# Two transformer layers with linear, Fourier and softmax mixing and gated FFNs

A Trainium2 kernel in Tile, and a series of changes to it. Each change is traced through the code, then its result is given.

Weights arrive by DMA in units of 16 slots, and each half unit is split into a float32r part `hi` by the scalar engine and a remainder `lo` by the vector engine; activations are kept as operand blocks of 512 columns that hold the same two parts for 256 tokens. `stat` keeps weights stationary and accumulates features by tokens, while `mov` keeps activations stationary and accumulates tokens by features. The helpers `parts`, `tiled`, `pairs` and `unpaired` define the column order of the blocks, of the streamed operand and of the PSUM banks. Five banks from `pacc` and three from `pax` hold the results, and generators queued with `side` run the norms, decays, scores and attention between weight halves. The framework derives every semaphore from the tiles that each instruction reads and writes.

## The inputs

The reference program's inputs, by name, type and shape:

~~~text
x: float32 [1, 256, 2048]
mix_norm_g: float32 [2, 2048]
w_in_even: float32 [1, 2048, 4128]
gate_up_fwd: float32 [1, 16, 512]
gate_bias_fwd: float32 [1, 512]
gate_up_bwd: float32 [1, 16, 512]
gate_bias_bwd: float32 [1, 512]
gla_norm_g: float32 [1, 256]
w_out_even: float32 [1, 2048, 2048]
w_qkv_odd: float32 [1, 2048, 6144]
q_norm_g: float32 [1, 128]
k_norm_g: float32 [1, 128]
rel_bias: float32 [32, 16]
w_out_odd: float32 [1, 2048, 2048]
ffn_norm_g: float32 [2, 2048]
w_gate: float32 [2, 2048, 5632]
w_up: float32 [2, 2048, 5632]
conv_w: float32 [2, 3, 5632]
conv_b: float32 [2, 5632]
w_down: float32 [2, 5632, 2048]
~~~

## The kernel

This version passes the check below.

~~~python
import numpy as np
import concourse.bass as bass
import concourse.tile as tile
from concourse import mybir
F32 = mybir.dt.float32
F32R = mybir.dt.float32r
I32 = mybir.dt.int32
U8 = mybir.dt.uint8
AF = mybir.ActivationFunctionType
ALU = mybir.AluOpType
AX = mybir.AxisListType
P = 128
D = 2048
T = 256
KT = D // P
FF = 5632
FT = FF // P
HEADS = 4
LEVELS = (64, 32, 16, 8, 4, 2, 1)
EPS = 1e-6
SLOT = 128
HALF = 8 * SLOT
UNIT = 16 * SLOT
CHUNK = 4
C_MIX = 0
C_FFN = 32
C_GLA = 64
C_QN = 66
C_KN = 67
N_PAR = 68
def chunks(ks, n=CHUNK):
    ks = list(ks)
    return [ks[i : i + n] for i in range(0, len(ks), n)]
def stat_groups(mat, n_out, ks, first=4, fine=0):
    ks = list(ks)
    out = [(mat, list(range(first)), chunks(ks[:fine], 1) + chunks(ks[fine:]))]
    for j in range(first, n_out):
        out.append((mat, [j], [ks]))
    return out
Q0 = stat_groups("q0", 4, range(KT), fine=KT)
K0 = stat_groups("k0", 4, range(KT), 1)
G0 = stat_groups("g0", 8, range(KT), 1)
O0 = stat_groups("o0", KT, range(KT))
U = [stat_groups(f"u{i}", 2 * FT, range(KT)) for i in range(2)]
DN = [stat_groups(f"d{i}", KT, range(FT)) for i in range(2)]
O1 = stat_groups("o1", KT, range(KT))
def slots_of(groups):
    return [(m, k, j) for m, js, ch in groups for c in ch for j in js for k in c]
def slots_of_block(mat, b):
    return [(mat, k, 4 * b + j) for k in range(KT) for j in range(4)]
def stream_slots():
    s = slots_of(Q0)
    s += [("z0", k, 0) for k in range(4)]
    s += slots_of(K0)
    for m in ("a0", "v0"):
        for b in range(2):
            s += slots_of_block(m, b)
    s += slots_of(G0) + slots_of(O0) + slots_of(U[0]) + slots_of(DN[0])
    for b in range(4):
        for m in ("q1", "k1", "v1"):
            s += slots_of_block(m, b)
    s += slots_of(O1) + slots_of(U[1]) + slots_of(DN[1])
    return s
class Stream:
    AHEAD = 2
    def __init__(self, k, src):
        self.k, self.src = k, src
        self.slots = stream_slots()
        self.at = 0
        self.halves = -(-len(self.slots) // 16) * 2
        self.raws = []
        self.ready = []
    def load_next(self):
        k, u = self.k, len(self.raws)
        raw = k.praw.tile([P, UNIT], F32, tag="raw", name=f"raw{u}")
        cuts = [0, 4, 8, 16] if u == 0 else [0, 8, 16] if u < 4 else [0, 16]
        for a, b in zip(cuts, cuts[1:]):
            if u < 4:
                k.load_x(4 * u + a // 4, 4 * u + b // 4)
            c = slice(a * SLOT, b * SLOT)
            k.nc.sync.dma_start(raw[:, c], self.src[u, :, c])
        self.raws.append(raw)
    def split_next(self):
        k, n = self.k, len(self.ready)
        while len(self.raws) < min(n // 2 + 3, self.halves // 2):
            self.load_next()
        part = self.raws[n // 2][:, (n % 2) * HALF : (n % 2 + 1) * HALF]
        hi = k.phl.tile([P, HALF], F32R, tag="hi", name=f"hi{n}")
        lo = k.plo.tile([P, HALF], F32R, tag="lo", name=f"lo{n}")
        step = HALF // 2 if n == 0 else HALF
        for a in range(0, HALF, step):
            c = slice(a, a + step)
            k.nc.scalar.copy(hi[:, c], part[:, c])
            k.nc.vector.tensor_sub(lo[:, c], part[:, c], hi[:, c])
        self.ready.append((hi, lo))
    def take(self, mat, kk, j, n=1):
        assert self.slots[self.at] == (mat, kk, j), (self.slots[self.at], mat, kk, j)
        half, off = divmod(self.at, 8)
        assert off + n <= 8
        if off == 0 and half > 0:
            self.k.side_step()
        while len(self.ready) < min(half + 1 + self.AHEAD, self.halves):
            self.split_next()
        hi, lo = self.ready[half]
        self.at += n
        s = slice(off * SLOT, (off + n) * SLOT)
        return hi[:, s], lo[:, s]
class Kern:
    def __init__(self, tc, I, out):
        self.tc, self.nc, self.I, self.out = tc, tc.nc, I, out
        self.lanes = [[], []]
        self.done = set()
        self.uid = 0
    def name(self, s):
        self.uid += 1
        return f"{s}_{self.uid}"
    def tmp(self, tag, cols=T, rows=P):
        bufs = 1 if tag in ("zT", "rq", "sqacc", "rbc") else 2
        return self.ptmp.tile([rows, cols], F32, tag=tag, name=self.name(tag), bufs=bufs)
    def small(self, tag, n, dt=F32):
        t = self.psm.tile([P, 16], dt, tag=tag, name=self.name(tag))
        return t[:, :n]
    def bank(self):
        return self.pax.tile([P, 512], F32, tag="ax", name=self.name("ax"))
    def accbank(self):
        return self.pacc.tile([P, 512], F32, tag="acc", name=self.name("acc"))
    def side_step(self):
        for lane in self.lanes:
            while lane:
                try:
                    next(lane[0])
                    break
                except StopIteration:
                    lane.pop(0)
    def side(self, steps, lane=0):
        self.lanes[lane].append(steps)
    def until(self, what):
        while what not in self.done:
            self.side_step()
    def drain(self):
        while any(self.lanes):
            self.side_step()
    def load_x(self, a, b):
        self.nc.sync.dma_start(self.hT[:, a:b], self.I["x"][:, a:b])
    def role(self, *ids, dt=F32):
        for i in ids:
            self.pages[i] = self.ppg.tile(
                [P, 2048], dt, tag=f"page{i}", name=self.name(f"page{i}")
            )
    def pg(self, i):
        return self.pages[i]
    def opnd(self, pages, k, new=False):
        if new and k % 4 == 0:
            self.role(pages[k // 4], dt=F32R)
        return self.pages[pages[k // 4]][:, (k % 4) * 512 : (k % 4 + 1) * 512]
    def parts(self, x):
        v = x.rearrange("p (a z c) -> p z a c", a=2, z=2)
        return v[:, 0], v[:, 1]
    def tiled(self, x):
        return x.rearrange("p (a c) -> p a c", a=2)
    def pairs(self, x):
        return x.rearrange("p (a c) -> p c a", a=2)
    def unpaired(self, x):
        return x.rearrange("p (c a) -> p a c", a=2)
    def split_into(self, dst, src):
        hi, lo = self.parts(dst)
        self.nc.scalar.copy(hi, self.tiled(src))
        self.nc.vector.tensor_sub(lo, self.tiled(src), hi)
    def rsqrt(self, v, n):
        nc = self.nc
        s = self.small("rs_s", n, I32)
        w = self.small("rs_w", n)
        y = self.small("rs_y", n)
        nc.vector.tensor_scalar(
            out=s, in0=v.bitcast(I32), scalar1=1, scalar2=None, op0=ALU.logical_shift_right
        )
        nc.vector.tensor_scalar(
            out=y.bitcast(I32), in0=s, scalar1=-1.0, scalar2=float(0x5F3759DF),
            op0=ALU.mult, op1=ALU.add,
        )
        for _ in range(3):
            nc.vector.tensor_mul(w, y, y)
            nc.vector.scalar_tensor_tensor(
                out=w, in0=w, scalar=-0.5, in1=v, op0=ALU.mult, op1=ALU.mult
            )
            nc.vector.scalar_tensor_tensor(
                out=y, in0=w, scalar=1.5, in1=y, op0=ALU.add, op1=ALU.mult
            )
        return y
    def norm_tile(self, j, gcol, stats=True):
        nc, h = self.nc, self.hT[:, j]
        g = self.par[:, gcol + j : gcol + j + 1]
        x = self.opnd((0, 1, 2, 3), j, True)
        hi, lo = self.parts(x)
        nc.scalar.activation(hi, self.tiled(h), AF.Copy, scale=g)
        nc.vector.scalar_tensor_tensor(
            out=lo, in0=self.tiled(h), scalar=g, in1=hi, op0=ALU.mult, op1=ALU.subtract
        )
        if stats:
            self.square_tile(j, nc.vector)
    def square_tile(self, j, eng):
        nc, h = self.nc, self.hT[:, j]
        if j == 0:
            self.acc = self.tmp("sqacc")
            nc.scalar.activation(self.acc, h, AF.Square)
        else:
            sq = self.tmp("sq")
            nc.scalar.activation(sq, h, AF.Square)
            eng.tensor_add(self.acc, self.acc, sq)
    def norm_stats(self, bcast=True, q=False):
        nc = self.nc
        self.rbc = self.rtok = None
        yield
        yield
        ps = self.bank()
        for t in range(2):
            nc.tensor.matmul(
                ps[:, t : t + 1], self.acc[:, t * P : (t + 1) * P], self.one, start=True, stop=True
            )
        ms = self.small("ms", 2)
        nc.vector.tensor_scalar(
            out=ms, in0=ps[:, 0:2], scalar1=1.0 / D, scalar2=EPS, op0=ALU.mult, op1=ALU.add
        )
        y = self.rsqrt(ms, 2)
        r = self.small("rtok", 2)
        nc.vector.tensor_copy(r, y)
        self.rtok = r
        yield
        yield
        yield
        if bcast:
            ps = self.bank()
            self.spread(ps, r)
            self.rbc = self.tmp("rbc")
            nc.scalar.copy(self.rbc, ps[:, 0:T])
            if q:
                self.rq = self.tmp("rq")
                nc.vector.tensor_scalar(
                    out=self.rq, in0=self.rbc, scalar1=P ** -0.5, scalar2=None, op0=ALU.mult
                )
    def spread(self, ps, r):
        for t in range(2):
            self.nc.tensor.matmul(
                ps[:, t * P : (t + 1) * P], r[:, t : t + 1].to_broadcast([P, P]), self.ident,
                start=True, stop=True,
            )
    def stat(self, groups, operand, evac):
        nc, late = self.nc, []
        def flush():
            for what in late:
                what()
            late.clear()
        def lower(ps, lo, x, last):
            return lambda: nc.tensor.matmul(
                ps[:, 0:T], lo, self.pairs(x)[:, 0:P], start=False, stop=last
            )
        for mat, js, ch in groups:
            ps = {j: self.accbank() for j in js}
            k0, k1 = ch[0][0], ch[-1][-1]
            for c in ch:
                for j in js:
                    for k in c:
                        if self.st.at % 16 == 0:
                            flush()
                        hi, lo = self.st.take(mat, k, j)
                        x = operand(k)
                        nc.tensor.matmul(ps[j], hi, self.pairs(x), start=k == k0, stop=False)
                        late.append(lower(ps[j], lo, x, k == k1))
                    if c is ch[-1]:
                        late.append(lambda j=j, b=ps[j]: evac(j, b))
        flush()
    def mov(self, mat, b, operand):
        nc = self.nc
        ps = [self.accbank(), self.accbank()]
        for k in range(KT):
            hi, lo = (self.pairs(w) for w in self.st.take(mat, k, 4 * b, 4))
            x = operand(k)
            for t in range(2):
                xh = x[:, t * T : t * T + P]
                xl = x[:, t * T + P : (t + 1) * T]
                nc.tensor.matmul(ps[t], xh, hi, start=k == 0, stop=False)
                nc.tensor.matmul(ps[t], xh, lo, start=False, stop=False)
                nc.tensor.matmul(ps[t], xl, hi, start=False, stop=k == KT - 1)
        return [self.unpaired(x) for x in ps]
    def join(self, ps, tag="t1", rows=P):
        t = self.tmp(tag)
        v = self.tiled(t[0:rows])
        self.nc.scalar.copy(v, self.unpaired(ps[0:rows, T:512]))
        self.nc.vector.tensor_add(v, self.unpaired(ps[0:rows, 0:T]), v)
        return t
    def consts(self):
        nc, I = self.nc, self.I
        self.par = self.pc.tile([P, N_PAR], F32, name="par")
        nc.scalar.dma_start(self.par, I["par"])
        self.one = self.pc.tile([P, 1], F32, name="one")
        nc.vector.memset(self.one, 1.0)
        warm = self.pc.tile([P, 1], F32, name="warm")
        nc.scalar.activation(warm, self.one, AF.Exp)
        idle = self.tmp("t1")
        nc.vector.memset(idle, 0.0)
        ps = self.bank()
        for _ in range(4):
            nc.tensor.matmul(ps[:, 0:T], idle[:, 0:P], idle, start=True, stop=True)
        self.gq = self.pc.tile([P, 1], F32, name="gq")
        nc.vector.tensor_scalar(
            out=self.gq, in0=self.par[:, C_QN : C_QN + 1], scalar1=P ** -0.5, scalar2=None,
            op0=ALU.mult,
        )
    def late_consts(self):
        nc, I = self.nc, self.I
        self.role(4, 5, 6, 7, 8, 9, 10, 11, 12, 13)
        yield
        self.tri = self.pc.tile([P, 3, P], F32, name="tri")
        nc.sync.dma_start(self.tri, I["tri"])
        self.ident = self.tri[:, 2]
        nc.sync.dma_start(self.pg(10)[0:33, 0:1024], I["gates"])
        yield
        for j in range(KT // 2):
            self.square_tile(j, nc.gpsimd)
        yield
        for j in range(KT // 2, KT):
            self.square_tile(j, nc.gpsimd)
        yield
        self.lev = self.pc.tile([P, len(LEVELS), P], U8, name="lev")
        lev = self.pg(9)[:, 0 : len(LEVELS) * P].rearrange("p (n t) -> p n t", t=P)
        nc.sync.dma_start(lev, I["lev"])
        nc.gpsimd.tensor_copy(self.lev, lev)
        yield
        nc.sync.dma_start(self.pg(8)[:, 0:1024], I["dft"])
        self.conv = self.pc.tile([P, 2, FT, 4], F32, name="conv")
        nc.sync.dma_start(self.conv, I["conv"])
        yield
    def mixer0(self):
        nc = self.nc
        normed = []
        def xu(k):
            while len(normed) < min(KT, k + 2 if k < 4 else 4 * (k // 4) + 8):
                self.norm_tile(len(normed), C_MIX, stats=False)
                normed.append(0)
            return self.opnd((0, 1, 2, 3), k)
        view = lambda i: self.pg(i).rearrange("p (a c) -> p a c", a=2)
        mixed = (9, 14, 5, 4)
        queries = []
        def evac_q(j, ps):
            queries.append((j, ps))
        def evac_k(j, ps):
            t = self.join(ps)
            nc.vector.tensor_mul(self.qk()[:, 1, j], t, self.rbc)
        gates = []
        def evac_g(j, ps):
            gates.append((j, ps))
            if len(gates) == 4:
                self.until("gla")
            if "gla" in self.done:
                flush()
        def flush():
            for j, ps in gates:
                t = self.join(ps)
                nc.vector.tensor_mul(t, t, self.rbc)
                sg = self.tmp("c")
                nc.scalar.activation(sg, t, AF.Silu)
                t = self.tmp("t2")
                nc.vector.tensor_mul(t, self.og()[:, j], sg)
                self.split_into(self.opnd(mixed, 8 + j, True), t)
            gates.clear()
        self.side(self.norm_stats(q=True))
        self.stat(Q0, xu, evac_q)
        ps = self.accbank()
        for s in range(4):
            hi, lo = self.st.take("z0", s, 0)
            for i in range(4):
                k, c = 4 * s + i, slice(32 * i, 32 * i + 32)
                x = self.pairs(xu(k))
                nc.tensor.matmul(ps[0:32], hi[:, c], x, start=k == 0, stop=False)
                nc.tensor.matmul(
                    ps[0:32, 0:T], lo[:, c], x[:, 0:P], start=False, stop=k == KT - 1
                )
        self.drain()
        for j, q in queries:
            t = self.join(q)
            nc.vector.tensor_mul(self.qk()[:, 0, j], t, self.rq)
        zT = self.tmp("zT")
        nc.vector.memset(zT[32:33], 1.0)
        t = self.join(ps, rows=32)
        nc.vector.tensor_mul(zT[0:32], t[0:32], self.rbc[0:32])
        self.side(self.log_decay(zT))
        self.stat(K0, xu, evac_k)
        self.side(self.gla_levels())
        for m, i in (("a0", 12), ("v0", 11)):
            for b in range(2):
                ps = self.mov(m, b, xu)
                for t in range(2):
                    nc.scalar.activation(
                        self.tiled(view(i)[:, t, 512 * b : 512 * b + 512]), ps[t], AF.Copy,
                        scale=self.rtok[:, t : t + 1],
                    )
            if m == "a0":
                self.side(self.fnet(view(12), mixed), 1)
        self.side(self.gla_out(view(11)))
        self.stat(G0, xu, evac_g)
        self.until("gla")
        flush()
        self.until("fnet")
        self.stat(O0, lambda k: self.opnd(mixed, k), self.residual(C_FFN))
        self.side(self.norm_stats())
        self.side(self.bias_rows())
    def qk(self):
        return self.pg(4).rearrange("p (a h t) -> p a h t", a=2, h=HEADS)
    def og(self):
        return self.pg(13).rearrange("p (j t) -> p j t", j=8)
    def log_decay(self, zT):
        nc = self.nc
        G = self.pg(10)
        la = self.pg(6).rearrange("p (t c) -> p t c", t=2)
        e = self.pg(7).rearrange("p (t c) -> p t c", t=2)
        yield
        yield
        for t in range(2):
            for d in range(2):
                ps = self.bank()
                c = slice(512 * d, 512 * d + 512)
                nc.tensor.matmul(
                    ps, zT[0:33, t * P : (t + 1) * P], G[0:33, c], start=True, stop=True
                )
                nc.scalar.activation(e[:, t, c], ps, AF.Abs)
                nc.scalar.activation(e[:, t, c], e[:, t, c], AF.Exp, scale=-1.0)
                nc.scalar.activation(e[:, t, c], e[:, t, c], AF.Ln, bias=1.0)
                nc.vector.scalar_tensor_tensor(
                    out=la[:, t, c], in0=ps, scalar=0.0, in1=e[:, t, c],
                    op0=ALU.min, op1=ALU.subtract,
                )
                yield
        yield
        bc = self.pg(5).rearrange("p (d h t) -> p d h t", d=2, h=HEADS)
        for t in range(2):
            for d in range(2):
                ps = self.bank()
                for h in range(HEADS):
                    nc.tensor.matmul(
                        ps[:, h * P : (h + 1) * P],
                        la[:, t, 512 * d + h * P : 512 * d + (h + 1) * P], self.tri[:, d],
                        start=True, stop=True,
                    )
                nc.scalar.copy(
                    bc[:, d, :, t * P : (t + 1) * P], ps.rearrange("p (h t) -> p h t", h=HEADS)
                )
                yield
    def gla_levels(self):
        nc, qk = self.nc, self.qk()
        at = self.pg(10).rearrange("p (s h t) -> p s h t", s=2, h=HEADS)
        bc = self.pg(5).rearrange("p (d h t) -> p d h t", d=2, h=HEADS)
        def scores(x, s, t):
            ps = self.bank()
            for h in range(HEADS):
                nc.tensor.matmul(
                    ps[:, h * P : (h + 1) * P], x[:, 1, h, s * P : (s + 1) * P],
                    x[:, 0, h, t * P : (t + 1) * P], start=True, stop=True,
                )
            return ps.rearrange("p (h t) -> p h t", h=HEADS)
        yield
        yield
        for t in range(2):
            ps = scores(qk, t, t)
            nc.scalar.activation(at[:, t, :, t * P : (t + 1) * P], ps, AF.Copy, scale=2.0)
            yield
        def decays(n, w):
            dp = self.pg(6 + n % 2)
            x = dp.rearrange("p (a h t) -> p a h t", a=2, h=HEADS)
            m = HEADS * (T // (2 * w))
            c = self.pg(5).rearrange("p (d m u t) -> p d m u t", d=2, m=m, u=2)
            dx = dp.rearrange("p (a m u t) -> p a m u t", a=2, m=m, u=2)
            mid_f = c[:, 0, :, 0, w - 1 : w].to_broadcast([P, m, w])
            mid_b = c[:, 1, :, 1, 0:1].to_broadcast([P, m, w])
            nc.vector.tensor_sub(dx[:, 1, :, 0], mid_f, c[:, 0, :, 0])
            nc.vector.tensor_sub(dx[:, 1, :, 1], mid_b, c[:, 1, :, 1])
            if w == P:
                nc.scalar.activation(dx[:, 0, :, 1], c[:, 0, :, 1], AF.Exp, scale=1.0 / 16)
                nc.scalar.activation(dx[:, 0, :, 0], c[:, 1, :, 0], AF.Exp, scale=1.0 / 16)
            else:
                nc.vector.tensor_sub(dx[:, 0, :, 1], c[:, 0, :, 1], mid_f)
                nc.vector.tensor_sub(dx[:, 0, :, 0], c[:, 1, :, 0], mid_b)
                nc.scalar.activation(x[:, 0], x[:, 0], AF.Exp, scale=1.0 / 16)
            nc.scalar.activation(x[:, 1], x[:, 1], AF.Exp, scale=1.0 / 16)
            return x
        def score_level(n, w, x):
            for t in range(2):
                if w == P:
                    ps = scores(x, t, 1 - t)
                    nc.scalar.copy(at[:, t, :, (1 - t) * P : (2 - t) * P], ps)
                else:
                    ps = scores(x, t, t)
                    nc.vector.copy_predicated(
                        at[:, t, :, t * P : (t + 1) * P],
                        self.lev[:, n - 1].unsqueeze(1).to_broadcast([P, HEADS, P]), ps,
                    )
        last = None
        for n, w in enumerate((P,) + LEVELS):
            x = decays(n, w)
            yield
            if last:
                score_level(*last)
            yield
            nc.vector.tensor_mul(x[:, 0], x[:, 0], qk[:, 0])
            nc.vector.tensor_mul(x[:, 1], x[:, 1], qk[:, 1])
            last = (n, w, x)
            yield
        yield
        score_level(*last)
        yield
    def gla_out(self, v):
        nc = self.nc
        at = self.pg(10).rearrange("p (s h t) -> p s h t", s=2, h=HEADS)
        og = self.og()
        ms = self.small("ms", 8)
        for h in range(HEADS):
            for u in range(2):
                ps = self.bank()
                for s in range(2):
                    nc.tensor.matmul(
                        ps[:, 0:T], v[:, s, h * T + u * P : h * T + (u + 1) * P], at[:, s, h],
                        start=s == 0, stop=s == 1,
                    )
                nc.scalar.activation(
                    og[:, 2 * h + u], ps[:, 0:T], AF.Copy,
                    scale=self.par[:, C_GLA + u : C_GLA + u + 1],
                )
                sq = self.tmp("t2")
                nc.scalar.activation(sq, ps[:, 0:T], AF.Square)
                if u == 0:
                    sq0 = sq
            nc.vector.tensor_add(sq, sq, sq0)
            yield
            ps = self.bank()
            for t in range(2):
                nc.tensor.matmul(
                    ps[:, t : t + 1], sq[:, t * P : (t + 1) * P], self.one, start=True, stop=True
                )
            nc.vector.tensor_scalar(
                out=ms[:, 2 * h : 2 * h + 2], in0=ps[:, 0:2], scalar1=1.0 / T, scalar2=EPS,
                op0=ALU.mult, op1=ALU.add,
            )
        r = self.rsqrt(ms, 8)
        yield
        for h in range(HEADS):
            ps = self.bank()
            self.spread(ps, r[:, 2 * h : 2 * h + 2])
            for u in range(2):
                j = 2 * h + u
                nc.vector.tensor_mul(og[:, j], og[:, j], ps[:, 0:T])
            yield
        self.done.add("gla")
    def fnet(self, a, mixed):
        nc = self.nc
        w = self.pg(8)
        cs = w[:, 0:512].rearrange("p (s c) -> p s c", s=2)
        cd = w[:, 512:768].rearrange("p (s c) -> p s c", s=2)
        sd = w[:, 768:1024].rearrange("p (s c) -> p s c", s=2)
        alt = self.tmp("sq").rearrange("p (s c) -> p s c", s=2)
        nc.vector.memset(alt, 0.0)
        for s in range(2):
            d = w[:, 1024 + 512 * s : 1536 + 512 * s]
            nc.vector.tensor_sub(d, a[:, s, 0::2], a[:, s, 1::2])
            nc.vector.tensor_reduce(
                out=alt[:, s, 0:P:32], in_=d.rearrange("p (g c) -> p g c", g=4),
                op=ALU.add, axis=AX.X,
            )
        yield
        yield
        ps = self.bank()
        for s in range(2):
            nc.tensor.matmul(ps[:, 0:129], alt[:, s], cs[:, s, 0:129], start=s == 0, stop=s == 1)
        half = self.tmp("rq")
        nc.scalar.activation(half[:, 0:129], ps[:, 0:129], AF.Copy, scale=1.0 / T)
        for grp in range(4):
            u = w[:, 1024 + 512 * (grp % 2) : 1536 + 512 * (grp % 2)]
            u = u.rearrange("p (i c) -> p i c", i=2)
            for i in range(2):
                ps = self.bank()
                for s in range(2):
                    nc.tensor.matmul(
                        ps[:, 0:T], a[:, s, grp * T + i * P : grp * T + (i + 1) * P], cs[:, s],
                        start=s == 0, stop=s == 1,
                    )
                nc.scalar.copy(u[:, i], ps[:, 0:T])
            yield
            yield
            ps = self.bank()
            for i in range(2):
                nc.tensor.matmul(
                    ps[:, 0:129], cd[:, i], u[:, i, 0:129], start=i == 0, stop=i == 1
                )
            for i in range(2):
                nc.tensor.matmul(
                    ps[:, 256:383], sd[:, i], u[:, i, 129:256], start=i == 0, stop=i == 1
                )
            even, odd = ps[:, 1:128], self.tmp("c")[:, 0:127]
            nc.scalar.copy(odd, ps[:, 256:383])
            for o in range(2):
                f = self.tmp("gr")
                one, two = f[:, 1:128], f[:, T - 1 : P : -1]
                if o:
                    one, two = two, one
                nc.vector.tensor_sub(one, even, odd)
                nc.vector.tensor_add(two, even, odd)
                nc.scalar.copy(f[:, 0:T:P], ps[:, 0:T:P])
                if o:
                    row = half[32 * grp : 32 * grp + 1]
                    nc.scalar.copy(f[0:1, 0:129], row[:, 0:129])
                    nc.scalar.copy(f[0:1, T - 1 : P : -1], row[:, 1:128])
                self.split_into(self.opnd(mixed, 2 * grp + o, True), f)
            yield
        self.done.add("fnet")
    def residual(self, gcol):
        nc = self.nc
        def evac(j, ps):
            h = self.hT[:, j]
            v = self.tiled(h)
            nc.vector.tensor_add(v, self.unpaired(ps[:, 0:T]), v)
            nc.vector.tensor_add(v, self.unpaired(ps[:, T:512]), v)
            if gcol is None:
                nc.scalar.dma_start(self.out[j], h)
            else:
                self.norm_tile(j, gcol)
        return evac
    def ffn(self, layer, gcol):
        nc = self.nc
        xu = lambda k: self.opnd((0, 1, 2, 3), k)
        hidden = lambda k, new=False: self.opnd(tuple(range(4, 15)), k, new)
        gates = {}
        def evac(j, ps):
            f, up = divmod(j, 2)
            if not up:
                w = lambda i: self.conv[:, layer, f, i : i + 1]
                t = self.join(ps)
                nc.vector.tensor_mul(t, t, self.rbc)
                c = self.tmp("c")
                nc.scalar.activation(c, t, AF.Identity, scale=w(1), bias=w(3))
                nc.vector.scalar_tensor_tensor(
                    out=c[:, 1:T], in0=t[:, 0 : T - 1], scalar=w(0), in1=c[:, 1:T],
                    op0=ALU.mult, op1=ALU.add,
                )
                nc.vector.scalar_tensor_tensor(
                    out=c[:, 0 : T - 1], in0=t[:, 1:T], scalar=w(2), in1=c[:, 0 : T - 1],
                    op0=ALU.mult, op1=ALU.add,
                )
                gr = self.tmp("gr")
                nc.scalar.activation(gr, c, AF.Gelu_apprx_tanh)
                nc.vector.tensor_mul(gr, gr, self.rbc)
                gates[f] = gr
            else:
                t = self.join(ps, "t2")
                nc.vector.tensor_mul(t, t, gates.pop(f))
                self.split_into(hidden(f, True), t)
        self.stat(U[layer], xu, evac)
        self.stat(DN[layer], hidden, self.residual(gcol))
        if gcol is not None:
            self.side(self.norm_stats(bcast=False))
    def bias_rows(self):
        nc, I = self.nc, self.I
        self.role(14)
        w = self.pg(14)
        rel, hot, cnt, b = w[0:32, 0:16], w[0:32, 512:1024], w[0:16, 1024:1536], w[0:16, 1536:2048]
        nc.gpsimd.dma_start(rel, I["rel"])
        nc.gpsimd.dma_start(hot, I["hot"])
        nc.gpsimd.dma_start(cnt, I["cnt"])
        for _ in range(4):
            yield
        ps = self.bank()
        nc.tensor.matmul(ps[0:16], rel, hot, start=True, stop=True)
        nc.vector.tensor_add(b, ps[0:16], cnt)
        self.brow = self.pd.tile([16, 512], F32, name="brow")
        nc.gpsimd.dma_start(self.brow, b)
        yield
    def load_bias(self, b):
        d = self.brow
        src = bass.AP(d.tensor, d.offset + 4 * b * 512, [[1, P], [512, 4], [1, 384]])
        self.nc.gpsimd.dma_start(self.bias(b), src)
    def bias(self, b):
        return self.pg(8 + b % 2)[:, 0:1536].rearrange("p (h j) -> p h j", h=4)
    def mixer1(self):
        nc = self.nc
        self.role(8, 9, 10)
        self.role(11, 12, 13, 14, dt=F32R)
        for b in range(2):
            self.load_bias(b)
        xu = lambda k: self.opnd((0, 1, 2, 3), k)
        tok = self.pg(10).rearrange("p (a t c) -> p a t c", a=2, t=2)
        v = self.pg(13).rearrange("p (z t c) -> p z t c", z=2, t=2)
        for b in range(4):
            for i, m in enumerate(("q1", "k1", "v1")):
                ps = self.mov(m, b, xu)
                for t in range(2):
                    r = self.rtok[:, t : t + 1]
                    if i < 2:
                        nc.scalar.activation(
                            self.tiled(tok[:, i, t]), ps[t], AF.Copy, scale=r
                        )
                    else:
                        hi, lo = (self.tiled(v[:, z, t]) for z in range(2))
                        self.split_scaled(hi, lo, ps[t], r)
                if i < 2:
                    self.side(self.head_norm(i, tok))
            self.side(self.attend(b, v))
        def att(k):
            if k >= 12:
                self.until("attend3")
            return self.opnd((4, 5, 6, 7), k)
        self.stat(O1, att, self.residual(C_FFN + KT))
        self.side(self.norm_stats())
    def split_scaled(self, hi, lo, src, scale):
        self.nc.scalar.activation(hi, src, AF.Copy, scale=scale)
        self.nc.vector.scalar_tensor_tensor(
            out=lo, in0=src, scalar=scale, in1=hi, op0=ALU.mult, op1=ALU.subtract
        )
    def heads(self):
        view = lambda i: self.pg(i).rearrange("p (a h t) -> p a h t", a=2, h=4)
        return view(11), view(12)
    def head_norm(self, i, tok):
        nc = self.nc
        ss = self.small("ss", 8)
        for t in range(2):
            sq = self.pg(8 + t)[:, 1536:2048]
            nc.scalar.activation(sq, tok[:, i, t], AF.Square)
            nc.vector.tensor_reduce(
                out=ss[:, 4 * t : 4 * t + 4], in_=sq.rearrange("p (h c) -> p h c", h=4),
                op=ALU.add, axis=AX.X,
            )
        ms = self.small("ms", 8)
        nc.vector.tensor_scalar(
            out=ms, in0=ss, scalar1=1.0 / P, scalar2=EPS, op0=ALU.mult, op1=ALU.add
        )
        r = self.rsqrt(ms, 8)
        for t in range(2):
            x = tok[:, i, t].rearrange("p (h c) -> p h c", h=4)
            nc.vector.tensor_mul(
                x, x, r[:, 4 * t : 4 * t + 4].unsqueeze(2).to_broadcast([P, 4, P])
            )
        yield
        yield
        yield
        col = self.gq if i == 0 else self.par[:, C_KN : C_KN + 1]
        for t in range(2):
            ps = self.bank()
            for h in range(4):
                nc.tensor.transpose(
                    ps[:, h * P : (h + 1) * P], tok[:, i, t, h * P : (h + 1) * P], self.ident
                )
            hi, lo = (x[:, i, :, t * P : (t + 1) * P] for x in self.heads())
            if i == 0:
                hi, lo = hi[:, :, ::-1], lo[:, :, ::-1]
            self.split_scaled(hi, lo, ps.rearrange("p (h t) -> p h t", h=4), col)
        yield
    def attend(self, b, v):
        nc = self.nc
        bias = self.bias(b)
        hh, hl = self.heads()
        pt = self.pg(14).rearrange("p (b z c) -> p b z c", b=2, z=2)
        probs = {}
        def softmax(h):
            for t in range(2):
                ps = self.bank()
                tt = slice(t * P, (t + 1) * P)
                for n, (q, k) in enumerate(((hh, hh), (hl, hh), (hh, hl))):
                    nc.tensor.matmul(
                        ps[:, 0:T], q[:, 0, h, tt], k[:, 1, h], start=n == 0, stop=n == 2
                    )
                p = self.tmp((("c", "gr"), ("t1", "t2"))[h % 2][t])
                mx = self.small("mx", 1)
                nc.vector.tensor_tensor_reduce(
                    out=p, in0=ps[:, 0:T], in1=bias[:, h, P * (1 - t) : P * (1 - t) + T],
                    scale=1.0, scalar=-3e38, op0=ALU.add, op1=ALU.max, accum_out=mx,
                )
                nm = self.small("nm", 1)
                nc.vector.tensor_scalar(
                    out=nm, in0=mx, scalar1=-1.0, scalar2=None, op0=ALU.mult
                )
                l = self.small("l", 1)
                nc.scalar.activation(p, p, AF.Exp, bias=nm, accum_out=l)
                rl = self.small("rl", 1)
                nc.vector.reciprocal(rl, l)
                nc.vector.tensor_scalar(
                    out=p, in0=p, scalar1=rl, scalar2=None, op0=ALU.mult
                )
                probs[h, t] = p
        def turn(h):
            ps = self.bank()
            for s in range(2):
                for t in range(2):
                    nc.tensor.transpose(
                        ps[:, s * T + t * P : s * T + (t + 1) * P],
                        probs[h, t][:, s * P : (s + 1) * P], self.ident,
                    )
            view = lambda x: x.rearrange("p (g q) -> p g q", q=P)
            hi, lo = (view(pt[:, h % 2, z])[:, :, ::-1] for z in range(2))
            nc.scalar.copy(hi, view(ps))
            nc.vector.tensor_sub(lo, view(ps), hi)
        def values(h):
            ps = self.bank()
            hc = slice(h * P, (h + 1) * P)
            for s in range(2):
                tc = slice(s * T, (s + 1) * T)
                for n, (zv, zp) in enumerate(((0, 0), (1, 0), (0, 1))):
                    nc.tensor.matmul(
                        ps[:, 0:T], v[:, zv, s, hc], pt[:, h % 2, zp, tc],
                        start=s + n == 0, stop=s == 1 and n == 2,
                    )
            self.split_into(self.opnd((4, 5, 6, 7), 4 * b + h, True), ps[:, 0:T])
        for step in range(4 + 3):
            if step >= 3:
                values(step - 3)
            if 2 <= step < 6:
                turn(step - 2)
            if step < 4:
                softmax(step)
            yield
        if b < 2:
            self.load_bias(b + 2)
        self.done.add(f"attend{b}")
    def run(self):
        tc = self.tc
        PS = bass.MemoryType.PSUM
        with (
            tc.tile_pool(name="pc", bufs=1) as self.pc,
            tc.tile_pool(name="ppg", bufs=1) as self.ppg,
            tc.tile_pool(name="praw", bufs=3) as self.praw,
            tc.tile_pool(name="phl", bufs=3) as self.phl,
            tc.tile_pool(name="plo", bufs=4) as self.plo,
            tc.tile_pool(name="ptmp", bufs=2) as self.ptmp,
            tc.tile_pool(name="psm", bufs=2) as self.psm,
            tc.tile_pool(name="pd", bufs=1, space=bass.MemoryType.DRAM) as self.pd,
            tc.tile_pool(name="pacc", bufs=5, space=PS) as self.pacc,
            tc.tile_pool(name="pax", bufs=3, space=PS) as self.pax,
        ):
            nc = self.nc
            self.hT = self.pc.tile([P, KT, T], F32, name="hT")
            self.pages = {}
            self.consts()
            self.st = Stream(self, self.I["w"])
            self.side(self.late_consts())
            self.mixer0()
            self.ffn(0, C_MIX + KT)
            self.mixer1()
            self.ffn(1, None)
def t5_bucket(rel):
    nb = 16
    ret = (rel > 0).astype(np.int32) * nb
    n = np.abs(rel)
    max_exact = nb // 2
    large = max_exact + (
        np.log(np.maximum(n, 1) / max_exact) / np.log(1024 / max_exact) * (nb - max_exact)
    ).astype(np.int32)
    large = np.minimum(large, nb - 1)
    return ret + np.where(n < max_exact, n, large)
def shape_constants():
    i = np.arange(P)
    tri = np.stack([i[:, None] <= i[None], i[:, None] >= i[None], i[:, None] == i[None]], 1)
    lev = np.stack(
        [
            (i[:, None] // (2 * w) == i[None] // (2 * w)) & (i[:, None] // w != i[None] // w)
            for w in LEVELS
        ],
        1,
    )
    n = np.arange(T)
    ang = 2 * np.pi * ((n[:, None] * n[None]) % T) / T
    cs = np.concatenate([np.cos(ang)[:, 0:129], np.sin(ang)[:, 1:128]], 1)
    dft = [m.reshape(2, P, -1) for m in (cs, np.cos(ang)[:, 0:P] / T, np.sin(ang)[:, 0:P] / T)]
    dft = np.concatenate([m.transpose(1, 0, 2).reshape(P, -1) for m in dft], 1)
    d = np.arange(512) - (T - 1)
    hot = np.arange(32)[:, None] == t5_bucket(d)[None]
    count = (np.abs(d) <= 64).astype(int) + (d % 4 == 0) + (d % 16 == 0)
    cnt = np.where(count > 0, np.log(np.maximum(count, 1)), -1e30)
    return {
        "tri": tri.astype(np.float32),
        "lev": lev.astype(np.float32),
        "dft": dft.astype(np.float32),
        "hot": hot.astype(np.float32),
        "cnt": np.ascontiguousarray(np.broadcast_to(cnt, (16, 512))).astype(np.float32),
    }
def cols(v):
    return np.asarray(v).reshape(-1, P).T
def pack(inp):
    inp = {k: np.asarray(v) for k, v in inp.items()}
    w_in = inp["w_in_even"][0]
    w_qkv = inp["w_qkv_odd"][0]
    mirror = np.concatenate([np.arange(P), [P], np.arange(T - 1, P, -1)])
    order = np.concatenate([g * T + mirror for g in range(4)] + [np.arange(1024, D)])
    mats = {
        "a0": w_in[:, 0:1024], "q0": w_in[:, 1024:1536], "k0": w_in[:, 1536:2048],
        "v0": w_in[:, 2048:3072], "g0": w_in[:, 3072:4096], "o0": inp["w_out_even"][0][order],
        "q1": w_qkv[:, 0:2048], "k1": w_qkv[:, 2048:4096], "v1": w_qkv[:, 4096:6144],
        "o1": inp["w_out_odd"][0], "d0": inp["w_down"][0], "d1": inp["w_down"][1],
    }
    for i in range(2):
        mats[f"u{i}"] = np.stack(
            [inp["w_gate"][i].reshape(D, FT, P), inp["w_up"][i].reshape(D, FT, P)], 2
        ).reshape(D, 2 * FF)
    z = w_in[:, 4096:4128].reshape(4, 4, P, 32).transpose(0, 2, 1, 3).reshape(4 * P, P)
    mats["z0"] = z
    slots = stream_slots()
    w = np.zeros((-(-len(slots) // 16) * 16, P, SLOT), np.float32)
    tiles = {m: a.reshape(-1, P, a.shape[1] // P, P) for m, a in mats.items()}
    for s, (m, k, j) in enumerate(slots):
        w[s] = tiles[m][k, :, j]
    w = np.ascontiguousarray(w.reshape(-1, 16, P, SLOT).transpose(0, 2, 1, 3)).reshape(-1, P, UNIT)
    gates = np.zeros((33, 1024), np.float32)
    gates[0:16, 0:512] = inp["gate_up_fwd"][0]
    gates[16:32, 512:1024] = inp["gate_up_bwd"][0]
    gates[32, 0:512] = inp["gate_bias_fwd"][0]
    gates[32, 512:1024] = inp["gate_bias_bwd"][0]
    par = np.concatenate(
        [
            cols(inp["mix_norm_g"]), cols(inp["ffn_norm_g"]), cols(inp["gla_norm_g"]),
            cols(inp["q_norm_g"]), cols(inp["k_norm_g"]),
        ],
        1,
    )
    conv = np.concatenate([inp["conv_w"], inp["conv_b"][:, None]], 1)
    conv = conv.reshape(2, 4, FT, P).transpose(3, 0, 2, 1)
    x = inp["x"][0].T.reshape(KT, P, T).transpose(1, 0, 2)
    arrays = {"w": w, "gates": gates, "par": par, "conv": conv, "x": x, "rel": inp["rel_bias"]}
    arrays.update(shape_constants())
    return {k: np.ascontiguousarray(v) for k, v in arrays.items()}
def kernel(
    x, mix_norm_g, w_in_even, gate_up_fwd, gate_bias_fwd, gate_up_bwd, gate_bias_bwd,
    gla_norm_g, w_out_even, w_qkv_odd, q_norm_g, k_norm_g, rel_bias, w_out_odd,
    ffn_norm_g, w_gate, w_up, conv_w, conv_b, w_down,
):
    import concourse.bacc as bacc
    from concourse.bass_utils import run_bass_kernel_spmd
    arrays = pack({
        "x": x, "mix_norm_g": mix_norm_g, "w_in_even": w_in_even, "gate_up_fwd": gate_up_fwd,
        "gate_bias_fwd": gate_bias_fwd, "gate_up_bwd": gate_up_bwd,
        "gate_bias_bwd": gate_bias_bwd, "gla_norm_g": gla_norm_g, "w_out_even": w_out_even,
        "w_qkv_odd": w_qkv_odd, "q_norm_g": q_norm_g, "k_norm_g": k_norm_g,
        "rel_bias": rel_bias, "w_out_odd": w_out_odd, "ffn_norm_g": ffn_norm_g,
        "w_gate": w_gate, "w_up": w_up, "conv_w": conv_w, "conv_b": conv_b, "w_down": w_down,
    })
    nc = bacc.Bacc("TRN2", target_bir_lowering=False, num_devices=1)
    I = {
        k: nc.dram_tensor(f"in_{k}", a.shape, mybir.dt.from_np(a.dtype), kind="ExternalInput").ap()
        for k, a in arrays.items()
    }
    out = nc.dram_tensor("out", (KT, P, T), F32, kind="ExternalOutput").ap()
    with tile.TileContext(nc) as tc:
        Kern(tc, I, out).run()
    r = run_bass_kernel_spmd(nc, [{f"in_{k}": a for k, a in arrays.items()}], core_ids=[0])
    o = r.results[0]["out"]
    return np.ascontiguousarray(o.reshape(D, T).T).reshape(1, T, D)
~~~

## The check

Each version is built for the chip and then run in the instruction-level simulator with its race detector on. The run must end, and the outputs must be finite and agree with the reference within bounds. A version can fail by a data race (a PSUM bank conflict among them), a semaphore race, a deadlock, NaN or inf, wrong values, a read of memory that it has not written, or a refusal by the build. The simulator fills memory that was never written with NaN and refuses most reads of bytes that still belong to an earlier tile. Tile gives a tile its slot at its first write; tiles of one tag take their slots in the order in which the code first writes them, while other ready work may be reordered; a deadlock over slots is found when the kernel is built.

## Change 1, to the kernel above

~~~diff
--- before.py
+++ after.py
@@ -264,7 +264,7 @@
                             flush()
                         hi, lo = self.st.take(mat, k, j)
                         x = operand(k)
-                        nc.tensor.matmul(ps[j], hi, self.pairs(x), start=k == k0, stop=False)
+                        nc.tensor.matmul(ps[j], hi, x, start=k == k0, stop=False)
                         late.append(lower(ps[j], lo, x, k == k1))
                     if c is ch[-1]:
                         late.append(lambda j=j, b=ps[j]: evac(j, b))
~~~

The first matmul of each step in `stat` now streams `x` in its stored column order instead of through `self.pairs`. Two things are to be checked: whether each column of `ps[j]` that `lower` accumulates into stands for the same token and part as the first matmul put there, and whether the evacuations, through `unpaired`, find hi and lo sums in the halves they read.

A block holds, by `parts`, hi of token tile 0 in columns 0:128, its lo in 128:256, hi of tile 1 in 256:384 and its lo in 384:512. Streamed as stored, column n of `x` goes to column n of `ps[j]`. `lower` still streams `self.pairs(x)[:, 0:P]` into `ps[:, 0:T]`, which puts the hi value of token 128a + c at column 2c + a. At column 1 the first matmul put token 1 and `lower` adds token 128. At column 128 the first put the lo part of token 0 and `lower` adds the hi part of token 64. The two disagree.

`join` reads `self.unpaired(ps[0:rows, 0:T])` and the same view of `T:512`, so token 1 is taken from columns 2 and 258. There the first matmul now puts the hi sums of tokens 2 and 130. Tokens 64 to 127 come from the even columns 128 to 254 and 384 to 510, where the first matmul puts lo sums only.

`residual` uses the same two views, so queries, keys, gates, hidden tiles and the residual `hT` all mix tokens, and the output values are wrong.

Verdict: it gives wrong values.

Result: the version gave wrong values.

~~~text
output 0 (1, 256, 2048): relative error 1.268e+00 (under 2e-2 is asked for); farthest at (0, 7, 1074): 362.5341796875 for -45.095298767089844
~~~

## Change 2, to the kernel above

~~~diff
--- before.py
+++ after.py
@@ -153,19 +153,9 @@
         if new and k % 4 == 0:
             self.role(pages[k // 4], dt=F32R)
         return self.pages[pages[k // 4]][:, (k % 4) * 512 : (k % 4 + 1) * 512]
-    def parts(self, x):
-        v = x.rearrange("p (a z c) -> p z a c", a=2, z=2)
-        return v[:, 0], v[:, 1]
-    def tiled(self, x):
-        return x.rearrange("p (a c) -> p a c", a=2)
-    def pairs(self, x):
-        return x.rearrange("p (a c) -> p c a", a=2)
-    def unpaired(self, x):
-        return x.rearrange("p (c a) -> p a c", a=2)
     def split_into(self, dst, src):
-        hi, lo = self.parts(dst)
-        self.nc.scalar.copy(hi, self.tiled(src))
-        self.nc.vector.tensor_sub(lo, self.tiled(src), hi)
+        self.nc.scalar.copy(dst[:, 0:T], src)
+        self.nc.vector.tensor_sub(dst[:, T:512], src, dst[:, 0:T])
     def rsqrt(self, v, n):
         nc = self.nc
         s = self.small("rs_s", n, I32)
@@ -191,10 +181,9 @@
         nc, h = self.nc, self.hT[:, j]
         g = self.par[:, gcol + j : gcol + j + 1]
         x = self.opnd((0, 1, 2, 3), j, True)
-        hi, lo = self.parts(x)
-        nc.scalar.activation(hi, self.tiled(h), AF.Copy, scale=g)
+        nc.scalar.activation(x[:, 0:T], h, AF.Copy, scale=g)
         nc.vector.scalar_tensor_tensor(
-            out=lo, in0=self.tiled(h), scalar=g, in1=hi, op0=ALU.mult, op1=ALU.subtract
+            out=x[:, T:512], in0=h, scalar=g, in1=x[:, 0:T], op0=ALU.mult, op1=ALU.subtract
         )
         if stats:
             self.square_tile(j, nc.vector)
@@ -251,9 +240,7 @@
                 what()
             late.clear()
         def lower(ps, lo, x, last):
-            return lambda: nc.tensor.matmul(
-                ps[:, 0:T], lo, self.pairs(x)[:, 0:P], start=False, stop=last
-            )
+            return lambda: nc.tensor.matmul(ps[:, 0:T], lo, x[:, 0:T], start=False, stop=last)
         for mat, js, ch in groups:
             ps = {j: self.accbank() for j in js}
             k0, k1 = ch[0][0], ch[-1][-1]
@@ -264,7 +251,7 @@
                             flush()
                         hi, lo = self.st.take(mat, k, j)
                         x = operand(k)
-                        nc.tensor.matmul(ps[j], hi, self.pairs(x), start=k == k0, stop=False)
+                        nc.tensor.matmul(ps[j], hi, x, start=k == k0, stop=False)
                         late.append(lower(ps[j], lo, x, k == k1))
                     if c is ch[-1]:
                         late.append(lambda j=j, b=ps[j]: evac(j, b))
@@ -273,20 +260,19 @@
         nc = self.nc
         ps = [self.accbank(), self.accbank()]
         for k in range(KT):
-            hi, lo = (self.pairs(w) for w in self.st.take(mat, k, 4 * b, 4))
+            hi, lo = self.st.take(mat, k, 4 * b, 4)
             x = operand(k)
             for t in range(2):
-                xh = x[:, t * T : t * T + P]
-                xl = x[:, t * T + P : (t + 1) * T]
+                xh = x[:, t * P : (t + 1) * P]
+                xl = x[:, T + t * P : T + (t + 1) * P]
                 nc.tensor.matmul(ps[t], xh, hi, start=k == 0, stop=False)
                 nc.tensor.matmul(ps[t], xh, lo, start=False, stop=False)
                 nc.tensor.matmul(ps[t], xl, hi, start=False, stop=k == KT - 1)
-        return [self.unpaired(x) for x in ps]
-    def join(self, ps, tag="t1", rows=P):
+        return ps
+    def join(self, ps, tag="t1"):
         t = self.tmp(tag)
-        v = self.tiled(t[0:rows])
-        self.nc.scalar.copy(v, self.unpaired(ps[0:rows, T:512]))
-        self.nc.vector.tensor_add(v, self.unpaired(ps[0:rows, 0:T]), v)
+        self.nc.scalar.copy(t, ps[:, T:512])
+        self.nc.vector.tensor_add(t, ps[:, 0:T], t)
         return t
     def consts(self):
         nc, I = self.nc, self.I
@@ -370,10 +356,9 @@
             hi, lo = self.st.take("z0", s, 0)
             for i in range(4):
                 k, c = 4 * s + i, slice(32 * i, 32 * i + 32)
-                x = self.pairs(xu(k))
-                nc.tensor.matmul(ps[0:32], hi[:, c], x, start=k == 0, stop=False)
+                nc.tensor.matmul(ps[0:32], hi[:, c], xu(k), start=k == 0, stop=False)
                 nc.tensor.matmul(
-                    ps[0:32, 0:T], lo[:, c], x[:, 0:P], start=False, stop=k == KT - 1
+                    ps[0:32, 0:T], lo[:, c], xu(k)[:, 0:T], start=False, stop=k == KT - 1
                 )
         self.drain()
         for j, q in queries:
@@ -381,7 +366,9 @@
             nc.vector.tensor_mul(self.qk()[:, 0, j], t, self.rq)
         zT = self.tmp("zT")
         nc.vector.memset(zT[32:33], 1.0)
-        t = self.join(ps, rows=32)
+        t = self.tmp("t1")
+        nc.scalar.copy(t[0:32], ps[0:32, T:512])
+        nc.vector.tensor_add(t[0:32], ps[0:32, 0:T], t[0:32])
         nc.vector.tensor_mul(zT[0:32], t[0:32], self.rbc[0:32])
         self.side(self.log_decay(zT))
         self.stat(K0, xu, evac_k)
@@ -391,7 +378,7 @@
                 ps = self.mov(m, b, xu)
                 for t in range(2):
                     nc.scalar.activation(
-                        self.tiled(view(i)[:, t, 512 * b : 512 * b + 512]), ps[t], AF.Copy,
+                        view(i)[:, t, 512 * b : 512 * b + 512], ps[t], AF.Copy,
                         scale=self.rtok[:, t : t + 1],
                     )
             if m == "a0":
@@ -614,9 +601,8 @@
         nc = self.nc
         def evac(j, ps):
             h = self.hT[:, j]
-            v = self.tiled(h)
-            nc.vector.tensor_add(v, self.unpaired(ps[:, 0:T]), v)
-            nc.vector.tensor_add(v, self.unpaired(ps[:, T:512]), v)
+            nc.vector.tensor_add(h, ps[:, 0:T], h)
+            nc.vector.tensor_add(h, ps[:, T:512], h)
             if gcol is None:
                 nc.scalar.dma_start(self.out[j], h)
             else:
@@ -692,12 +678,9 @@
                 for t in range(2):
                     r = self.rtok[:, t : t + 1]
                     if i < 2:
-                        nc.scalar.activation(
-                            self.tiled(tok[:, i, t]), ps[t], AF.Copy, scale=r
-                        )
+                        nc.scalar.activation(tok[:, i, t], ps[t], AF.Copy, scale=r)
                     else:
-                        hi, lo = (self.tiled(v[:, z, t]) for z in range(2))
-                        self.split_scaled(hi, lo, ps[t], r)
+                        self.split_scaled(v[:, 0, t], v[:, 1, t], ps[t], r)
                 if i < 2:
                     self.side(self.head_norm(i, tok))
             self.side(self.attend(b, v))
~~~

The four layout helpers are removed, and operand blocks, weights and PSUM results all use plain column order, with hi in `0:T` and lo in `T:512`. Two things are to be checked: whether every writer and reader of an operand block, including `mov` and the z0 loop, agrees on that layout, and whether every evacuation reads its bank in the order in which the matmuls filled it.

`norm_tile` and `split_into` are the two writers of the operand blocks that `stat`, `mov` and the z0 loop read, and both put hi of token n in column n and lo in column T + n. `stat` streams the whole block, and `lower` streams `x[:, 0:T]`, all 256 hi values. The z0 loop does the same with `xu(k)` and `xu(k)[:, 0:T]`. In `mov`, `xh` is `t * P : (t + 1) * P`, the hi part of tile `t`, and `xl` starts at T + t * P, its lo part. The writers and readers agree.

In `stat` and z0, bank column n is then the hi sum of token n, `lower` and the second z0 matmul add to that same column, and T + n is the lo sum. `join`, the z0 copy and add, and `residual` add columns n and T + n into token n, the order of `rbc` and `hT`. In `mov` the four weight slots stream unpermuted, so bank column n is feature 512b + n. The writes into `view(i)`, `tok[:, i, t]` and `v[:, z, t]` are flat 512-column slices read in that feature order, so every value keeps its place.

Verdict: it passes the check.

Result: the version passed the check.

## Change 3, to the kernel above

~~~diff
--- before.py
+++ after.py
@@ -191,10 +191,9 @@
         nc, h = self.nc, self.hT[:, j]
         g = self.par[:, gcol + j : gcol + j + 1]
         x = self.opnd((0, 1, 2, 3), j, True)
-        hi, lo = self.parts(x)
-        nc.scalar.activation(hi, self.tiled(h), AF.Copy, scale=g)
+        nc.scalar.activation(x[:, 0:T], h, AF.Copy, scale=g)
         nc.vector.scalar_tensor_tensor(
-            out=lo, in0=self.tiled(h), scalar=g, in1=hi, op0=ALU.mult, op1=ALU.subtract
+            out=x[:, T:512], in0=h, scalar=g, in1=x[:, 0:T], op0=ALU.mult, op1=ALU.subtract
         )
         if stats:
             self.square_tile(j, nc.vector)
~~~

`norm_tile` now writes the hi part to columns `0:T` of its operand block and the lo part to `T:512`, in place of the views from `parts`. Two things are to be checked: whether `stat` and the z0 loop, through `pairs`, find hi and lo where they expect them, and whether the slices `xh` and `xl` in `mov` select the hi and lo parts of token tile `t`.

`pairs` sends block column 256a + c to streamed position 2c + a. With hi now in `0:T` and lo in `T:512`, position 2c is the hi value of token c and position 2c + 1 its lo value, for c from 0 to 255. `stat` therefore fills `ps[:, 0:T]` with hi and lo of tokens 0 to 127 in turn, and `T:512` with those of tokens 128 to 255. `join` reads position 2c + a of each half as token 128a + c: token 0 becomes the hi sum of token 0 plus that of token 128, and token 128 becomes the sum of two lo parts. The z0 loop streams through `pairs` too and mixes them alike. This is first met in `self.stat(Q0, xu, evac_q)`.

In `mov`, `xh` for tile 0 is columns 0:128, hi of tile 0, but `xl` is 128:256, hi of tile 1. For tile 1, `xh` is 256:384, lo of tile 0, and `xl` is 384:512, lo of tile 1.

Queries, keys, values, gates and `a0` all add parts of different tokens, and the output values are wrong.

Verdict: it gives wrong values.

Result: the version gave wrong values.

~~~text
output 0 (1, 256, 2048): relative error 1.215e+00 (under 2e-2 is asked for); farthest at (0, 39, 413): 121.06090545654297 for -139.72158813476562
~~~

## Change 4, to the kernel above

~~~diff
--- before.py
+++ after.py
@@ -391,7 +391,7 @@
                 ps = self.mov(m, b, xu)
                 for t in range(2):
                     nc.scalar.activation(
-                        self.tiled(view(i)[:, t, 512 * b : 512 * b + 512]), ps[t], AF.Copy,
+                        view(i)[:, t, 512 * b : 512 * b + 512], ps[t], AF.Copy,
                         scale=self.rtok[:, t : t + 1],
                     )
             if m == "a0":
~~~

The evacuation of `a0` and `v0` in `mixer0` now writes a flat 512-column slice of `view(i)` instead of its `tiled` view. Two things are to be checked: whether `nc.scalar.activation` accepts this output against the three-dimensional `ps[t]` that `mov` returns, and whether walking both in order puts each feature in the column that `fnet` and `gla_out` read.

`mov` returns `self.unpaired(x)` of each bank, a view of 128 partitions by 2 by 256 that reads column 2c + a at index (a, c). The new output is one run of 512 columns on the same 128 partitions. The Trainium skill's page "SBUF — State Buffer" states that an operand is one start address with its own step and count pairs, so the input keeps two runs of 256 at step 2 and the output one run at step 1. Both name 512 elements per partition. `nc.tensor.matmul(ps[j], hi, self.pairs(x), start=k == k0, stop=False)` likewise joins a flat operand to a 256 by 2 one.

In `mov`, `self.pairs(w)` streams weight column 256a + c to bank column 2c + a. The view's walk, a = 0 and then a = 1, meets features 0 to 511 of the block in order, and the flat slice takes them in columns 512b to 512b + 511. The `tiled` view of that contiguous slice names the same addresses in the same sequence. `fnet` slices features at `grp * T + i * P` and `gla_out` at `h * T + u * P`, so both find feature f in column f.

Verdict: it passes the check.

Result: the version passed the check.
